# A change to a kernel

A Trainium2 kernel in raw Bass. Each change is traced through the code before it is run; then its result is given, and at the end why.

## The inputs

From the reference program:

~~~python
D_MODEL = 1024
BATCH = 1
SEQ = 256
DEPTH = 1
GRID_W = 64
CTX_LEN = 256
N_MIXERS = 2
A_HEADS = 4
A_DK = 128
A_DV = 256
N_DIR = 2
CHUNK = 64
D_FF = 2816
EPS = 1e-6
A_PROJ = 2 * A_HEADS * A_DK + A_HEADS * A_DV + D_MODEL + 2 * N_DIR * A_HEADS
N_A = sum(1 for i in range(DEPTH) if i % N_MIXERS == 0)
N_B = DEPTH - N_A
DEPTH_2 = 2
N_A_LAYERS = DEPTH_2 // 2
N_B_LAYERS = DEPTH_2 - N_A_LAYERS
N_SUBLAYERS = 3
GLA_HEADS = 4
GLA_DK = D_MODEL // 2 // GLA_HEADS
GLA_DV = D_MODEL // GLA_HEADS
GLA_GATE_RANK = 16
GLA_TAU = 16.0
GLA_CHUNK = 64
MLA_HEADS = 8
QK_NOPE = 128
QK_ROPE = 64
V_HEAD = 128
KV_LORA = 256
Q_LORA = 384
ROPE_THETA = 10000.0
Q_BLOCK = 128
MAX_POS_OFFSET = 1024
_drawn_inputs = setup_inputs
def setup_inputs(seed=0):
    out = dict(first_inputs(seed))
    for name, value in second_inputs(seed + 1).items():
        if name != "x":
            out[name + "_2"] = value
    return out
def setup_inputs(seed=0):
    import zlib
    import numpy as np
    out = dict(_drawn_inputs(seed))
    spreads = {}
    factors = {'g_ffn': 3.145,
     'a_head_gain': 5.197,
     'f_b_conv': 8.0,
     'kv_cond_b_2': 8.0,
     'mla_g_q_2': 3.983}
    for name, (base, spread) in spreads.items():
        noise = np.random.default_rng([zlib.crc32(name.encode()), seed]).standard_normal(out[name].shape)
        drawn = base * np.exp(spread * noise) if base else spread * noise
        out[name] = __import__('jax').numpy.asarray(drawn.astype(out[name].dtype))
    for name, factor in factors.items():
        out[name] = (out[name] * factor).astype(out[name].dtype)
    return out
~~~

## The kernel

This version passes the check below. Parts that the changes do not touch are left out, as marked.

~~~python
import concourse.bass as bass
from concourse import mybir
from contextlib import ExitStack
import numpy as np
D, SEQ, FF = 1024, 256, 2816
P = 128
DT = D // P
FT = FF // P
HEADS, DK, DV, CHUNK = 4, 128, 256, 64
MLA_HEADS, ROPE, Q_LORA = 8, 64, 384
EPS = 1e-6
TILES = 16
# ... lines 13 to 30 left out
STAGES = ["lstm", "f0", "f1", "gla", "f2", "f3", "mla", "f4"]
NEXT = dict(zip(STAGES, ["f0", "f1", "gla", "f2", "f3", "mla", "f4", None]))
# ... lines 33 to 54 left out
def build(nc, w_stream, m_stream, w_gup, xT, ctxT, c_cols, c_row, c2_row, cols_d, const_d,
# ... lines 56 to 60 left out
    with ctx:
# ... lines 62 to 339 left out
        for _name in ("x1", "ctx", "f0", "f1", "gla", "f2", "f3", "kv", "mla", "f4"):
            MODULATED[_name] = _n
            _n += 8 if _name in ("x1", "ctx") else 4 if _name == "kv" else 10
        def dve_modulate(dve, n, A, sh, stage, src, hi=hhi, lo=hlo):
# ... lines 344 to 357 left out
        def act_modulate(act, sh, stage, hi=hhi):
# ... lines 359 to 363 left out
        for _name in ("x1", "ctx", "lstm_y", "f0", "f1", "gla", "gla_y", "f2", "f3", "kv", "mla", "mla_y", "f4"):
# ... lines 365 to 379 left out
        PRE = {"f0": (24, 32, 2), "f1": (M_COND[0], M_COND[0] + 8, 3), "gla": (M_COND[0] + 24, M_COND[0] + 32, 4),
# ... lines 381 to 383 left out
        POST_COEF = {"f1": 10, "gla": 11, "f2": 12, "f3": 13, "mla": 14, "f4": 15}
# ... lines 385 to 388 left out
        OUT_LAST = {"lstm": C_LSTM + 16, "gla": C_GLA + 16, "mla": C_MLA_OUT + 3}
# ... lines 390 to 615 left out
        def mods(dve, n):
            for _ in range(n):
                dve_mod_unit(dve, units[0])
                units[0] += 1
        def dve_mod_bias(dve, a, b):
            dve.wait_ge(s_mused, b - FIRST_MODS)
            link(dve, nc.vector.tensor_tensor(mod[:, a:b], mod[:, a:b], cols[:, a:b], ALU.add))
# ... lines 623 to 626 left out
        def dve_gate_coef(dve, stage):
            if stage in PLAIN:
                a = 16 if stage == "lstm" else 40
                dve.wait_ge(s_mused, a + 8 - FIRST_MODS)
                nc.vector.tensor_tensor(mod[:, a:a + 8], mod[:, a:a + 8], cols[:, a:a + 8], ALU.add).then_inc(s_cgo, 1)
                return
            layer, sub, w = {"f1": (0, 0, 0.5), "gla": (0, 1, 1.0), "f2": (0, 2, 0.5),
                             "f3": (1, 0, 0.5), "mla": (1, 1, 1.0), "f4": (1, 2, 0.5)}[stage]
            a = M_COND[layer] + (3 * sub + 2) * DT
            nc.vector.scalar_tensor_tensor(out=coef[:, POST_COEF[stage]], in0=mod[:, a:a + DT], scalar=w,
                                           in1=ng(layer, sub, 1), op0=ALU.mult, op1=ALU.mult).then_inc(s_cgo, 1)
        def dve_pre_coef(dve, pre):
# ... lines 639 to 643 left out
            else:
                layer, sub = {"f1": (0, 0), "gla": (0, 1), "f2": (0, 2), "f3": (1, 0), "mla": (1, 1), "f4": (1, 2)}[pre]
# ... lines 646 to 699 left out
                    for k in range(DT):
                        ins = mm2(bank[up_pair(t) + m][:], c0 + t, m * DT + k, hh[:, k], k == 0)
                ins.then_inc(s_pe, 1)
            pe.wait_ge(s_add, ADDS * (f + 1) - 1)
            if f == 3:
                pe.wait_ge(s_h, U["kv"] + 4)
            last = FT // 2 - 2
            for d in range(last):
                pe.wait_ge(s_lo, c0 + FT + d + 1)
                if d == 2:
                    pe.wait_ge(s_prod, FT * (f + 1) - 2)
                    pe_gate_row(pe, name, (4, 5))
                if d == 3 and f == 0:
                    pe.wait_ge(s_prod, FT)
                    pe_row(pe, (6, 7), col("g_final", 0, 8), s_gft)
                pe.wait_ge(s_hid, FT * f + 2 * d + 2)
                pe_out_chunk(pe, c0 + FT + d, 2 * d, hid_hi, hid_lo, d == 0)
            pe.wait_ge(s_lo, c0 + FT + last + 2)
            pe.wait_ge(s_hid, FT * (f + 1))
            pre = NEXT[f"f{f}"]
            if f == 0:
                pe_out_last(pe, c0 + FT + last, 2 * last, hid_hi, hid_lo)
                pe_pre(pe, pre, 0)
            elif f < 4:
                pe_out_last(pe, c0 + FT + last, 2 * last, hid_hi, hid_lo, mid=lambda: pe_pre(pe, pre, 0, (0,)))
                pe_pre(pe, pre, 0, (1,))
            else:
                pe_out_last(pe, c0 + FT + last, 2 * last, hid_hi, hid_lo, mid=lambda: pe_turn_out(pe, 0))
                pe_turn_out(pe, 1)
        def conv_columns(t):
            return [cols[:, COL[n][0] + t:COL[n][0] + t + 1] for n in ("cw0", "cw1", "cw2", "cb")]
        def act_ffn(act, f, rows=lambda t: None, after=()):
            c0, after = C_FFN[f], dict(after)
            act_split(act, c0 + 2)
            act.wait_ge(s_fill, f + 1)
            nc.scalar.activation(TW[:, 0], bank[4][:], ACT.Copy).then_inc(s_ub, 1)
            if f == 3:
                for b in range(2):
                    act_scaled(act, "kv", 0, range(4 * b, 4 * b + 4))
            act_split(act, c0 + 3)
            act.wait_ge(s_pe, c0 + 2)
            nc.scalar.activation(TW[:, 1], bank[5][:], ACT.Copy).then_inc(s_ub, 1)
            if f == 3:
                for b in range(2):
                    act_scaled(act, "kv", 1, range(4 * b, 4 * b + 4))
            act_split(act, c0 + 4)
            if f == 0:
                act.wait_ge(s_c2, 16)
                nc.scalar.activation(cb2, cb2, ACT.Silu).then_inc(s_cb, 1)
            for t in range(FT):
                if t < 2:
                    act.wait_ge(s_ft, f + 1)
                    gate = up_bank(t)[:, 0:SEQ]
                else:
                    b, gate = up_pair(t), GU[:, t % 2, 0]
                    act.wait_ge(s_pe, c0 + t + 1)
                    if t >= 4:
                        act.wait_ge(s_prod, FT * f + t - 1)
                    nc.scalar.activation(GU[:, t % 2], banks[:, b:b + 2, SEQ:], ACT.Copy).then_inc(s_part, 1)
                    act_split(act, c0 + t + 3)
                    act.wait_ge(s_add, ADDS * f + t - 1)
                if f == 0:
                    w = conv_columns(t)
                    nc.scalar.activation(CG, gate, ACT.Identity, bias=w[3], scale=w[1]).then_inc(s_cstep, 1)
                    act.wait_ge(s_conv, t + 1)
                    gate = CG
                nc.scalar.activation(SG[:, t % 3], gate, ACT.Silu).then_inc(s_silu, 1)
                act.wait_ge(s_prod, FT * f + t + 1)
                nc.scalar.activation(hid_hi[:, t], T[:, t % 3], ACT.Copy).then_inc(s_hidhi, 1)
                rows(t)
            for d in range(FT // 2 - 1):
                act_split(act, c0 + FT + d + 3)
                if d == 2:
                    act_gate_row(act, f"f{f}", (4, 5))
                if d == 3 and f == 0:
                    act.wait_ge(s_gft, 1)
                    for h in range(2):
                        nc.scalar.activation(gfin[:, h * 512:(h + 1) * 512], bank[6 + h][:], ACT.Copy)\
                            .then_inc(s_gfin, 1)
                if d in after:
# ... lines 780 to 786 stand in the diff
                dve.wait_ge(s_hidhi, FT * f + t + 1)
                nc.vector.tensor_tensor(hid_lo[:, t], T[:, t % 3], hid_hi[:, t].bitcast(f32),
                                        ALU.subtract).then_inc(s_hid, 1)
            for t in range(FT):
                for c in (2, 3, 4) if t == 0 else () if t <= 2 else (t + 2,):
                    dve_split(dve, c0 + c)
                    if f == 3 and c < 4:
                        for b in range(2):
                            dve_kv_piece(dve, c - 2, b)
                if t < 2:
                    gate, value = up_bank(t)[:, 0:SEQ], up_bank(t)[:, SEQ:]
                else:
                    b, (gate, value) = up_pair(t), (GU[:, t % 2, m] for m in range(2))
                    dve.wait_ge(s_part, ADDS * f + t - 1)
                    nc.vector.tensor_tensor(GU[:, t % 2], GU[:, t % 2], banks[:, b:b + 2, 0:SEQ], ALU.add)\
                        .then_inc(s_add, 1)
                    mods(dve, min(UP_UNITS[f][t], 1))
                if f == 0:
                    w = conv_columns(t)
                    dve.wait_ge(s_cstep, 2 * t + 1)
                    if t >= 2:
                        dve.wait_ge(s_add, t - 1)
                    nc.vector.scalar_tensor_tensor(out=CG[:, 64:256], in0=gate[:, 0:192], scalar=w[0], in1=CG[:, 64:256],
                                                   op0=ALU.mult, op1=ALU.add).then_inc(s_cstep, 1)
                    dve.wait_ge(s_cstep, 2 * t + 2)
                    nc.vector.scalar_tensor_tensor(out=CG[:, 0:192], in0=gate[:, 64:256], scalar=w[2], in1=CG[:, 0:192],
                                                   op0=ALU.mult, op1=ALU.add).then_inc(s_conv, 1)
                if t:
                    rest(t - 1)
                dve.wait_ge(s_silu, FT * f + t + 1)
                if t == 0:
                    dve.wait_ge(s_h, U["kv"] + 4 if f == 3 else U[f"f{f}"] + 11)
                if FT * f + t > 2:
                    dve.wait_ge(s_hid, FT * f + t - 2)
                if t >= 2:
                    dve.wait_ge(s_add, ADDS * f + t - 1)
                nc.vector.tensor_tensor(T[:, t % 3], SG[:, t % 3], value, ALU.mult).then_inc(s_prod, 1)
                mods(dve, UP_UNITS[f][t] if t < 2 else max(UP_UNITS[f][t] - 1, 0))
                after_up(t)
            rest(FT - 1)
            for d in range(FT // 2):
                dve_split(dve, c0 + FT + d + 2)
                mods(dve, DOWN_UNITS[f][d])
                if d in after:
                    after[d]()
        s_in = [sem(f"inputs_loaded{j}") for j in range(8)]
        s_gup, s_c2 = sem("gla_gate_weights_loaded"), sem("second_c_loaded")
        s_out = sem("output_stored")
        s_bc = sem("decay_rows_broadcast")
        s_scol, s_c4h, s_c4 = sem("c_silu"), sem("c_rounded"), sem("c_split")
        s_mrow, s_mT, s_mm0 = sem("first_mods_rows"), sem("first_mods_columns"), sem("first_mods_read")
        s_xt, s_xc = sem("x_tokens_transposed"), sem("x_tokens_copied")
        s_cb = sem("c_rows_silu")
        s_eps = sem("eps_set")
        s_qk, s_vb = sem("qk_bank_read"), sem("v_bank_read")
        s_gr = sem("gates_read")
        s_ga, s_gd = sem("gate_exp_ln"), sem("gate_rows")
        s_uT, s_uc = sem("u_columns"), sem("u_columns_read")
        s_os, s_sg = sem("o_bank_read"), sem("o_sigmoid")
        s_s = sem("qk_scores")
        s_arg, s_e = sem("decay_exponents"), sem("decay_weights")
        s_p, s_num, s_rc = sem("weighted_scores"), sem("head_rows"), sem("denominators_inverted")
        s_y0, s_y1, s_yr = sem("first_direction_scaled"), sem("directions_added"), sem("head_rows_rstd")
        s_yn, s_yt = sem("head_rows_normalised"), sem("head_rows_turned")
        s_y = sem("gated_tile")
        EXPS = 6
        def row_bank(t, d):
            return bank[4 + 2 * t + d]
        def turned_bank(h):
            return bank[3 if h < HEADS - 1 else 4]
        def pe_lstm(pe):
            c = C_LSTM
            pe.wait_ge(s_c4, 1)
            for k in range(DT):
                if k == 4:
                    pe.wait_ge(s_in[6], 16)
                    pe_stat(pe, N_X1)
                pe.wait_ge(s_lo, k + 1)
                for g in range(4):
                    mm(bank[g][:], c4[:, k], w_hi(k, g * 512, (g + 1) * 512), k == 0)
# ... lines 867 to 1124 left out
        def dve_lstm(dve):
# ... lines 1126 to 1171 left out
            mods(dve, 2)
            for j in range(2):
# ... lines 1174 to 1180 left out
                mods(dve, 2)
# ... lines 1182 to 1193 left out
            mods(dve, 2)
            dve_split(dve, c + 7)
            mods(dve, 2)
# ... lines 1197 to 1200 left out
            mods(dve, 2)
# ... lines 1202 to 1209 left out
            mods(dve, 2)
# ... lines 1211 to 1213 left out
            mods(dve, 2)
# ... lines 1215 to 1244 left out
            def directions(h, t):
                u = 2 * h + t
                dve.wait_ge(s_y0, u + 1)
                nc.vector.scalar_tensor_tensor(out=YA[:, t], in0=row_bank(t, 1)[:, 0:DV], scalar=den[:, u, 1:2],
                                               in1=YA[:, t], op0=ALU.mult, op1=ALU.add).then_inc(s_y1, 1)
            def normalise(h, t):
                u = 2 * h + t
                dve.wait_ge(s_yr, u + 1)
                if h >= 2:
                    dve.wait_ge(s_yt, h - 1)
                nc.vector.tensor_scalar(YB[:, h % 2, t], YA[:, t], yr[:, u, 2:3], None, ALU.mult).then_inc(s_yn, 1)
            def gated(h):
                dve.wait_ge(s_yt, h + 1)
                dve.wait_ge(s_sg, 1)
                if h >= 2:
                    dve.wait_ge(s_h, U["lstm_y"] + 2 * h - 2)
                for v in range(2):
                    nc.vector.scalar_tensor_tensor(out=T[:, 2 * (h % 2) + v], in0=turned_bank(h)[:, v * SEQ:(v + 1) * SEQ],
                                                   scalar=col("gain", 2 * h + v), in1=OS[:, 2 * h + v],
                                                   op0=ALU.mult, op1=ALU.mult).then_inc(s_y, 1)
            def rest_head(h):
                for v in range(2):
                    j = 2 * h + v
                    dve.wait_ge(s_hhi, U["lstm_y"] + j + 1)
                    nc.vector.tensor_tensor(hlo[:, j], T[:, j % 4], hhi[:, j].bitcast(f32), ALU.subtract)\
                        .then_inc(s_h, 1)
            dve.wait_ge(s_in[5], 16)
            exponents(0)
            mods(dve, 2)
            dve_gate_coef(dve, "lstm")
            values_read(1)
            dve_split(dve, c + 11)
            weighted(0)
            mods(dve, 1)
            exponents(1)
            mods(dve, 1)
            weighted(1)
            invert(0, 0)
            directions(0, 0)
            invert(0, 1)
            directions(0, 1)
            dve_split(dve, c + 12)
            normalise(0, 0)
            normalise(0, 1)
            mods(dve, 1)
            exponents(2)
            mods(dve, 1)
            weighted(2)
            invert(1, 0)
            directions(1, 0)
            invert(1, 1)
            directions(1, 1)
            exponents(3)
            normalise(1, 0)
            normalise(1, 1)
            dve_split(dve, c + 13)
            mods(dve, 1)
            weighted(3)
            invert(2, 0)
            mods(dve, 1)
            directions(2, 0)
            invert(2, 1)
            directions(2, 1)
            gated(0)
            invert(3, 0)
            rest_head(0)
            gated(1)
            normalise(2, 0)
            normalise(2, 1)
            directions(3, 0)
            invert(3, 1)
            gated(2)
            directions(3, 1)
            rest_head(1)
            dve_split(dve, c + 14)
            normalise(3, 0)
            normalise(3, 1)
            rest_head(2)
            dve_split(dve, c + 15)
            gated(HEADS - 1)
# ... lines 1325 to 1331 stand in the diff
            dve_split(dve, c + 18)
        def pe_swiglu(pe, f):
            pe_ffn(pe, f)
        def act_swiglu(act, f):
            stage = f"f{f}"
            def rows(t):
                if f == 3 and t == 1:
                    act.dma_start(CG.bitcast(i32), pos_d.partition_broadcast(P)).then_inc(s_pos, 16)
# ... lines 1340 to 1353 stand in the diff
                    return
                bias(dve, f)
# ... lines 1356 to 1363 stand in the diff
            dve_ffn(dve, f, gates, after)
            dve_boundary(dve, stage)
        s_vf = sem("gla_first_values")
        s_gb, s_z, s_zr = sem("gla_bank_read"), sem("gate_products"), sem("gate_products_read")
        s_gln, s_gsc, s_gex = sem("gla_gate_ln"), sem("gla_gate_scan"), sem("gla_gate_exp")
        s_qkd, s_gvb, s_r = sem("gla_qk_decayed"), sem("gla_v_bank_read"), sem("gla_r_bank_read")
        s_att, s_attr, s_kut = sem("gla_scores"), sem("gla_scores_read"), sem("gla_keys_transposed_read")
        s_upd, s_st, s_o = sem("gla_updates"), sem("gla_states"), sem("gla_head_output")
        def upd(n):
            return bank[2 + n % 2][:, (n // 2) * DV:(n // 2 + 1) * DV]
        def gla_bank(h):
            return bank[(5, 6)[h % 2]]
        def pe_gla(pe):
            c = C_GLA
            pe.wait_ge(s_lo, c + 2)
            for t in range(2):
                for k in range(DT):
                    pe.wait_ge(s_h, second_ready("gla", k) if t else first_ready("gla", k))
                    ins = mm3w(bank[4 + t][:], c + k // 4, (k % 4) * 512, tok(hhi, k, t), tok(hlo, k, t), k == 0)
                    if t and k % 4 == 3:
                        ins.then_inc(s_pe, 1)
                    if t == 0 and k == DT - 2:
                        pe_pre(pe, "gla", 1)
                if t == 0:
                    ins.then_inc(s_vf, 1)
            pe.wait_ge(s_lo, c + 3)
            for k in range(DT):
                ins = mm3(bank[6][:, 0:SEQ], c + 2, k, hhi[:, k], hlo[:, k], k == 0)
            ins.then_inc(s_pe, 1)
            pe_pair(pe, c + 3, 7)
            pe.wait_ge(s_gb, 1)
            pe.wait_ge(s_gvb, 2)
            pe.wait_ge(s_gup, 16)
            for h in range(HEADS):
                ins = mm(bank[4 + h // 2][:, (h % 2) * SEQ:(h % 2 + 1) * SEQ], wgu[:, h * DK:(h + 1) * DK], glow[:],
                         h % 2 == 0)
            ins.then_inc(s_z, 1)
            pe_pair(pe, c + 4, 6)
            pe.wait_ge(s_gb, 2)
            pe_pair(pe, c + 5, 7)
            pe.wait_ge(s_zr, 2)
            pe_pair(pe, c + 6, 4)
            his = [lambda k, t=t: tok(hhi, k, t) for t in range(2)]
            los = [lambda k, t=t: tok(hlo, k, t) for t in range(2)]
            for j in range(2):
                pe_wide(pe, c + 7 + j, 4 * j, [bank[2][:], bank[3][:]], his, los)
            def gate(j):
                if j >= 2:
                    pe.wait_ge(s_r, j - 1)
                pe_pair(pe, c + 9 + j, (6, 4)[j % 2])
            def scores(h):
                if h:
                    pe.wait_ge(s_attr, h)
                    pe.wait_ge(s_kut, h)
                for t in range(2):
                    tt = slice(t * P, (t + 1) * P)
                    mm(bank[0][:, tt], GK[:, h, tt], GQ[:, h, tt], t == 0)
                for t in range(2):
                    tt = slice(t * P, (t + 1) * P)
                    ins = nc.tensor.transpose(bank[1][:, tt], GKU[:, h, tt], ident)
                ins.then_inc(s_att, 1)
            def updates(h):
                pe.wait_ge(s_kut, h + 1)
                if h:
                    pe.wait_ge(s_st, 3 * h)
                for n in range(3):
                    half = slice(64 * (n % 2), 64 * (n % 2) + 64)
                    ins = mm(upd(n), kut[h % 2][half, n // 2], GV[half, n // 2, h * DV:(h + 1) * DV], n < 2)
                ins.then_inc(s_upd, 1)
            def output(h):
                pe.wait_ge(s_attr, h + 1)
                pe.wait_ge(s_st, 3 * h + 3)
                if h >= 2:
                    pe.wait_ge(s_y, 2 * HEADS + 2 * h - 2)
                o = gla_bank(h)
                for v in range(2):
                    for t in range(2):
                        mm(o[:, v * SEQ + t * P:v * SEQ + (t + 1) * P],
                           GV[:, t, h * DV + v * P:h * DV + (v + 1) * P], att[h % 2][:, t], v == 0 and t == 0)
                    for n in range(1, 4):
# ... lines 1444 to 1478 left out
            pe_gate_row(pe, "gla", (4, 5))
# ... lines 1480 to 1482 left out
        def act_gla(act):
# ... lines 1484 to 1546 left out
            act_gate_row(act, "gla", (4, 5))
            act_split(act, c + 18)
            act_boundary(act, "gla")
        def dve_gla(dve):
            c = C_GLA
            dve_gate_coef(dve, "gla")
            for j in range(2, 4):
                dve_split(dve, c + j)
            def read(j):
# ... lines 1556 to 1564 left out
                if j:
                    mods(dve, 1)
# ... lines 1567 to 1587 left out
            mods(dve, 1)
# ... lines 1589 to 1591 left out
            mods(dve, 1)
# ... lines 1593 to 1629 left out
            mods(dve, 1)
            states(0)
            dve_split(dve, c + 12)
            mods(dve, 1)
            masked(1)
            dve_split(dve, c + 13)
            mods(dve, 1)
# ... lines 1637 to 1645 left out
            mods(dve, 2)
# ... lines 1647 to 1649 left out
            mods(dve, 1)
            for j in range(17, 19):
                dve_split(dve, c + j)
            bias(dve, "gla")
            dve_pre_coef(dve, "f2")
            dve_boundary(dve, "gla")
# ... lines 1656 to 1764 left out
        def dve_kv(dve):
# ... lines 1766 to 1768 left out
            dve_gate_coef(dve, "mla")
# ... lines 1770 to 1885 left out
        def dve_mla(dve):
# ... lines 1887 to 1923 left out
            mods(dve, 2)
            for j in range(2, 6):
                dve_split(dve, c + j)
                mods(dve, 1)
# ... lines 1928 to 2127 left out
~~~

## The check

Each version is built for the chip and then run in the instruction-level simulator with its race detector on. The run must end, and the outputs must be finite and agree with the reference within bounds. A version can fail by a data race, a semaphore race, a deadlock, NaN or inf, wrong values, a read of memory that it has not written, or a refusal by the build. The simulator fills memory that was never written with NaN and refuses most reads of bytes that still belong to an earlier tile.

## Change 1, to the kernel above

~~~diff
--- before.py
+++ after.py
@@ -780,7 +780,7 @@
                     after[d]()
         UP_UNITS = [[2, 1, 1, 0, 1] + [1, 0, 1, 1, 0] * 3 + [1, 0], [2, 1] + [1] * 20, [2, 1] + [1] * 20,
                     [2, 1] + [1] * 20, [0] + [1] * 8 + [0] * 13]
-        DOWN_UNITS = [[2, 1, 2, 1, 2, 1, 2, 2, 2, 0, 0]] + [[2, 1, 2, 1, 2, 1, 2, 1, 1, 0, 0]] * 3 + [[0] * 11]
+        DOWN_UNITS = [[1] * 9 + [0, 0]] + [[2] * 7 + [1, 1, 0, 0]] * 3 + [[0] * 11]
         def dve_ffn(dve, f, after_up=lambda t: None, after=()):
             c0, after = C_FFN[f], dict(after)
             def rest(t):
@@ -1325,7 +1325,6 @@
             mods(dve, 1)
             rest_head(HEADS - 1)
             dve_split(dve, c + 16)
-            mods(dve, 3)
             dve_mod_bias(dve, 24, 40)
             dve_pre_coef(dve, "f0")
             dve_split(dve, c + 17)
@@ -1340,14 +1339,14 @@
             act_ffn(act, f, rows, {7: lambda: act_cos_sin(act)} if f == 3 else ())
             act_boundary(act, stage)
         def bias(dve, stage):
-            a, b = {0: (48, 72), 1: (72, 96), "gla": (96, 120), 2: (120, 152), 3: (160, 184), 4: (184, 200)}[stage]
+            a, b = {0: (48, 64), 1: (72, 96), "gla": (96, 112), 2: (120, 152), 3: (160, 184), 4: (184, 200)}[stage]
             dve_mod_bias(dve, a, b)
         def dve_swiglu(dve, f):
             stage = f"f{f}"
             def gates(t):
-                if (f, t) in ((0, 4), (3, 4), (4, 9)):
+                if (f, t) in ((0, 4), (1, 9), (2, 9), (3, 4), (4, 9)):
                     if f:
-                        dve_mod_bias(dve, *((152, 160) if f == 3 else (200, 208)))
+                        dve_mod_bias(dve, *{1: (64, 72), 2: (112, 120), 3: (152, 160), 4: (200, 208)}[f])
                     dve_gate_coef(dve, stage)
             def coefs():
                 if f == 4:
@@ -1356,8 +1355,6 @@
                 dve_pre_coef(dve, NEXT[stage])
                 if f == 2:
                     dve_pre_coef(dve, "kv")
-            if f in (1, 2):
-                dve_gate_coef(dve, stage)
             after = {FT // 2 - 2: coefs}
             if f == 3:
                 after.update({0: lambda: dve_angles(dve, 0), 1: lambda: dve_angles(dve, 1)})
~~~

### Trace

1. The hunks, in order.
- `DOWN_UNITS`: f0 goes from 15 units to 9. f1, f2 and f3 go from 13 to 16 each. f4 stays at 0.
- `dve_lstm`: `mods(dve, 3)` is removed before `dve_mod_bias(dve, 24, 40)`.
- `bias`: stage 0 now ends at column 64 (was 72), and gla at 112 (was 120).
- `gates`: f1 and f2 are added at t = 9, with column ranges (64,72) and (112,120).
- `dve_swiglu`: the early `dve_gate_coef` for f1 and f2 is removed.
- Touched: `mod`, `cols`, `coef`, `s_mused`, `s_cgo`. No tile, bank or shape is new.

2. Which columns does each gate use? `a = M_COND[layer] + (3 * sub + 2) * DT`, and the ranges put M_COND[0] at 48. So f1 uses 64..72, gla 88..96 and f2 112..120. The new ranges (64,72) and (112,120) are exactly what the shortened `bias` ranges drop, so each column still gets its bias once. The f1 gate at t = 9 comes before `coefs` at d = 9 on DVE, as before. Coverage closes.

3. What is the unit? The waits are `dve.wait_ge(s_mused, b - FIRST_MODS)`, counted in columns. The body of `dve_mod_unit` and the value of FIRST_MODS are left out. The last column is 208 and the lstm gate starts at 16, so FIRST_MODS = 16 would ask for 192 in all at f4, t = 9. Does the earlier schedule fit one column per unit? The printed lstm calls are 2, then 2 × 2 in the j loop, then five of 2: 16. After `exponents(0)` come 2 and six of 1: 24. One more after `gated(HEADS - 1)` makes 25, and the removed 3 made 28.

4. Old totals: f0 up is 5 + 9 + 1 = 15 and down 15, so 58 units, against stage 0's old need of 72 − 16 = 56. f1 adds 23 + 13, giving 94, against 96 − 16 = 80. gla prints 8 plus the `if j` trips, whose count is left out; 4 trips would give 106 against 104. f2 then gives 142 against 136, f3 178 against 168, mla's 6 gives 184 against 184, and f4's 8 gives 192 against 192. The model fits every constant of the passing code.

5. New totals at the ends of stages: lstm 25 against 40 − 16 = 24 closes. f0: 25 + 15 + 9 = 49 against 64 − 16 = 48 closes. f1 at t = 9: 49 + 2 + 1 + 8 = 60 against 72 − 16 = 56 closes. f1 end: 49 + 39 = 88 against 80. gla end: 100 against 96. f2 at t = 9: 111 against 104; f2 end 139 against 136. f3 at t = 4: 139 + 6 = 145 against 144. f3 end: 178 against 168. mla: 184. f4: 192. The removed 3 + 6 equals the added 9.

6. One wait lies inside f0: `(f, t)` = (0, 4) calls `dve_gate_coef(dve, "f0")`, where a = 40 and `dve.wait_ge(s_mused, a + 8 - FIRST_MODS)` asks for 32. Does f0's up loop reach it? Units for t = 0..4 are 2, 1, 1, 0, 1 = 5; `after_up(t)` runs after both `mods` calls of trip t. Old: 28 + 5 = 33 ≥ 32. New: 25 + 5 = 30 < 32. The next units belong to t = 5 (1), 6 (0) and 7 (1), all later in the DVE program, and the cut `DOWN_UNITS` come later still. If s_mused rises only with DVE's own units, nothing can raise it to 32.

7. Could another engine raise s_mused? The increment is left out. The name and the use by `dve_mod_bias`, which needs the finished columns of `mod`, point to `dve_mod_unit`; the exact fit in step 4 agrees. The Trainium skill says VectorE's queue is strict FIFO, so later units cannot pass the blocked wait. ACT then stalls at `act.wait_ge(s_prod, ...)`.

8. Could the lstm j loop hold more than two trips? One extra trip would make 32 and close the wait, but then gla would need only 2 `if j` trips for the total. PE's gla order has five banks read before the wide products (the low-rank bank and four pairs), which suits 4 trips better. This doubt stays, since the lines between are left out.

9. Races: the moved f1 and f2 gates follow `dve_mod_bias` on DVE, as the f3 and f4 gates do, and `pe_gate_row` comes at d = 2, after t = 9. How `link` orders the add before the gate read is left out; the printed change shows no new unordered access.

10. Forecast: the end-of-stage budgets were rebalanced, but the f0 gate at t = 4 lost the three lstm units it stood on. DVE waits there for 32 with 30 units issued, on every schedule, so a deadlock is expected. The remaining doubt is the hidden loop count.

Verdict before the run: it deadlocks (chance of passing: 22 in 100).

### Result

The version deadlocked.

~~~text
DeadlockException: Deadlock detected!
simulate(): machine quiescent with 12 timeline(s) still parked — deadlock:
  Core 0: DVE waits for an instruction of its own.
  Core 0: DVE is stuck at I-11122 (TensorTensor, kernel.py:631): mod_used (Sem111) is 30 and must be >= 32. DVE I-11128 (TensorScalarPtr, kernel.py:613) would add 1, but comes 3 instructions after this wait, on the same engine; 161 more instructions would add to it.
  Core 0: PL is stuck at I-14549 (EventSemaphore, just after kernel.py:2009): barrier_Pool_Activation_PE_DVE_SP_gather (Sem96) is 0 and must be >= 4. ACT I-14540 (Drain, just after kernel.py:468) would add 1, but comes 1210 instructions after I-8538, where ACT is stuck; 3 more instructions would add to it.
  Core 0: SP is stuck at I-13835 (DMACopy, kernel.py:1978): mod_used (Sem111) is 30 and
~~~

## Trying a fix

Step 6 found this fault: `I-11122` is the add in `dve_gate_coef` for f0, waiting for `mod_used` 32 at 30, with DVE's next unit behind it. The repair must place that gate after two more units. The SP line is cut and may hold a separate ordering limit.

~~~diff
--- before.py
+++ after.py
@@ -1345,5 +1345,5 @@
             stage = f"f{f}"
             def gates(t):
-                if (f, t) in ((0, 4), (1, 9), (2, 9), (3, 4), (4, 9)):
+                if (f, t) in ((0, 9), (1, 9), (2, 9), (3, 4), (4, 9)):
                     if f:
                         dve_mod_bias(dve, *{1: (64, 72), 2: (112, 120), 3: (152, 160), 4: (200, 208)}[f])
~~~

Units at t = 5, 7 and 8 bring 30 to 33, so the wait for 32 at t = 9 closes. The gate still precedes its row at d = 2, and the order of increments on `s_cgo` is kept. The other budgets close as in step 5. The risk is the left-out order of DMAs on SP: with up to nine fewer units used by the end of f0, a load waiting on `s_mused` could hold back a weight tile. Chance of passing: 77 in 100.

The patched version passed the check.

The run confirms that the patched version gets past the gate and that no left-out order of DMAs on SP stops it; it was not run on a chip. The patch cures the fault, keeps the whole change and gives up the early place of the f0 gate. Two more units issued ahead of trip 4's gate would also meet the count. No other printed place needs mending.

## Why change 1 failed

The rule comes from the code and the message: a wait on an engine's own count must be met by increments that do not stand behind it. The Trainium skill's PSUM page says VectorE's queue is strict FIFO, so a chip would hang too (not run). Before the change the three lstm units protected this gate: 28 + 5 = 33, one above its need.

The trace in hindsight. The forecast was right. Step 6 decided it. One side claim, in step 7, is false. Steps 3 and 4 inferred `FIRST_MODS` = 16 and one increment per unit from the passing totals; the message bears them out, and 30 + 1 + 161 = 192 matches step 5's final total. Step 8's open doubt about the `j` loop (`for j in range(2):` is printed, the lines after it are partly left out) is settled: a further trip would have given 32. Step 7's doubt about another engine is settled for this wait: the increment the message names is DVE's own. Its claim that ACT stalls at `act.wait_ge(s_prod, ...)` is false by the printed code: DVE issues the product of t = 4, which brings `s_prod` to 5, before `after_up(4)`, so ACT's printed `s_prod` waits are met up to the first one of t = 5. The next printed wait that cannot be met is `act.wait_ge(s_add, ADDS * f + t - 1)` at t = 5, which asks for 4 with `s_add` at 3, unless the left-out `act_split`, or the wait on `s_pe` before it, whose increments in PE's up loop are partly left out, holds ACT sooner. The message gives no source line for ACT's stall and does not show PE's. Step 9 rested on the left-out body of `link`; the patched version keeps those f1 and f2 gates and ran clean in the simulator.

To carry over. When units of work are moved later on an engine that waits on a count of its own units, recount the units issued before every such wait, including those in the middle of a stage, and not only the totals at stage ends.
